# A change to a kernel

A Trainium2 kernel in raw Bass. Each change is traced through the code before it is run; then its result is given, and at the end why.

## The inputs

From the reference program:

~~~python
D_MODEL = 1024
BATCH = 1
SEQ = 256
DEPTH = 2
D_ATTN = 512
ATTN_HEADS = 4
ATTN_QK_DIM = 64
ATTN_V_DIM = 128
Q_BLOCK = 128
REL_BUCKETS = 32
REL_MAX_DISTANCE = 128
SUBLN_EPS = 1e-5
D_HYENA = 512
HYENA_ORDER = 2
HYENA_SHORT_CONV = 3
N_DIRS = 2
FILTER_BANDS = 16
FILTER_EMB = 2 * FILTER_BANDS + 1
FILTER_WIDTH = 64
FAST_DECAY_PCT = 0.3
SLOW_DECAY_PCT = 1.5
DECAY_TARGET = 1e-2
NORM_EPS = 1e-6
FILTER_CH = N_DIRS * HYENA_ORDER * D_HYENA
W_IN_COLS = 4 * D_ATTN + 4 * D_HYENA + 2 * D_MODEL
CHUNK = 64
HEAD_DIM = 64
FOX_HEADS = 8
FOX_DIM = FOX_HEADS * HEAD_DIM
GLA_HEADS = 4
GLA_DK = 64
GLA_DV = 128
GLA_QK = GLA_HEADS * GLA_DK
GLA_V = GLA_HEADS * GLA_DV
GLA_RANK = 16
GLA_TAU = 16.0
MIX_WIDTH = FOX_DIM + GLA_V
IN_COLS = 3 * FOX_DIM + FOX_HEADS + 2 * GLA_QK + 2 * GLA_V + GLA_RANK
S5_GROUP = 16
S5_GROUPS = D_MODEL // S5_GROUP
S5_STATE = 64
D_FF = 2816
N_EXPERTS = 8
TOP_K = 2
EXPERT_FF = 2816
N_EVEN = (DEPTH + 1) // 2
N_ODD = DEPTH // 2
EPS = 1e-6
def setup_inputs(seed=0):
    out = dict(first_inputs(seed))
    for name, value in second_inputs(seed + 1).items():
        if name != "x":
            out[name + "_2"] = value
    return out
def setup_inputs(seed=0):
    import zlib
    import numpy as np
    out = dict(_drawn_inputs(seed))
    spreads = {}
    factors = {'conv_b': 8.0,
     'flt_b1': 6.013,
     'flt_b2': 4.48,
     'flt_b3': 4.301,
     'flt_freq': 8.0,
     'e_norm_mix_2': 5.955,
     'e_mod_mix_b_2': 5.137,
     'e_fox_fb_2': 3.648,
     'e_gla_w2_2': 2.721,
     'e_gla_b2_2': 26.849,
     'e_gla_norm_2': 8.0,
     'e_norm_ffn_2': 5.324,
     'e_mod_ffn_b_2': 5.459,
     'o_norm_mix_2': 32.37,
     'o_mod_mix_b_2': 8.0,
     'o_lam_re_2': 64.0,
     'o_lam_im_2': 46.6,
     'o_log_dt_2': 50.728,
     'o_b_re_2': 64.0,
     'o_b_im_2': 64.0,
     'o_c_re_2': 64.0,
     'o_c_im_2': 64.0,
     'o_w_glu_2': 2.738,
     'o_norm_ffn_2': 4.242,
     'o_mod_ffn_b_2': 5.735}
    for name, (base, spread) in spreads.items():
        noise = np.random.default_rng([zlib.crc32(name.encode()), seed]).standard_normal(out[name].shape)
        drawn = base * np.exp(spread * noise) if base else spread * noise
        out[name] = __import__('jax').numpy.asarray(drawn.astype(out[name].dtype))
    for name, factor in factors.items():
        out[name] = (out[name] * factor).astype(out[name].dtype)
    return out
~~~

## The kernel

This version passes the check below. Parts that the changes do not touch are left out, as marked.

~~~python
from contextlib import ExitStack
import numpy as np
import concourse.bass as bass
from concourse import mybir
P = 128
D = 1024
KT = D // P
S = 256
TT = S // P
DEPTH = 2
FF = 2816
FFC = FF // 256
EXPERTS = 8
CH = 4096
CHF = 6144
RING = 4
# ... lines 17 to 31 left out
    0, 8, 40, 48, 50, 51, 52, 308, 308, 436, 500, 532, 564)
E_MB = 596
# ... lines 34 to 41 stand in the diff
MOD_CHUNKS = 12
GROUPS_1 = 36 + MOD_CHUNKS + MOD_CHUNKS // 2
MODS = 4
LOADS = [("w", c) for c in range(4)]
for _c in range(MOD_CHUNKS):
    LOADS += [("m", _c), ("w", 4 + _c)]
LOADS_1 = len(LOADS)
def layer_steps():
    g = [("proj", c, h) for c in range(CHUNKS_1) for h in range(4 if c in (PA, PH) else 2)]
    after = {
        0: [("f_sine", 0, 0)],
        1: [("f_sine", 1, 0)],
        2: [("f_sine", 2, 0), ("turn", 0, 0)],
        3: [("f_out", 0, 0)],
        4: [("f_out", 1, 0)],
# ... lines 57 to 84 left out
GROUP = {step: n for n, step in enumerate(s for s in STEPS if s[0] in ("proj", "mod", "modmul"))}
assert len(GROUP) == GROUPS_1
LOAD_END = [max(n for (name, c, _), n in GROUP.items() if name == {"w": "proj", "m": "modmul"}[kind] and c == chunk) + 1
            for kind, chunk in LOADS]
# ... lines 89 to 97 stand in the diff
    after = {1: [("gate", 0)], 5: [("fscore", 0)]}
    stage = [[("fscore", h)] for h in range(1, 8)] + [[]] * 3
# ... lines 100 to 127 left out
def model(nc, a, out):
    ctx = ExitStack()
    with ctx:
        def sb(name, n):
            return ctx.enter_context(nc.sbuf_tensor(name, [P, n], F32))
        bank = [ctx.enter_context(nc.psum_tensor(f"bank{i}", [P, 512], F32)) for i in range(8)]
        arena = sb("arena", 48128)
        vec = sb("vec", V_N)
        ev = sb("ev", E_N)
        cst = sb("cst", C_N)
        mods = sb("mods", 8 * 3 * MODS)
        small = sb("small", 96)
        crep = sb("crep", KT * 32)
        itab = ctx.enter_context(nc.sbuf_tensor("itab", [P, ITEMS + 1], mybir.dt.int32))
        def view(at, *shape):
            n = int(np.prod(shape))
            assert at + n <= 48128, (at, shape)
            v = arena[:, at:at + n]
            if len(shape) == 1:
                return v
            names = "abcde"[:len(shape)]
            return v.rearrange(f"p ({' '.join(names)}) -> p {' '.join(names)}",
                               **{c: k for c, k in zip(names, shape)})
        ring = [view(CH * i, CH) for i in range(RING)]
        ringf = [view(CHF * i, CHF) for i in range(RING)]
        LOW = RING * CH
        x = view(RING * CHF, TT, D)
        hT = view(RING * CHF + 2048, KT, S)
        W = RING * CHF + 4096
        ident = cst[:, C_ID:C_ID + P]
        revid = cst[:, C_REV:C_REV + P]
        ones = cst[:, C_ONE:C_ONE + P]
# ... lines 160 to 220 left out
        glr = view(LOW + 5504, S)
        rst = view(LOW + 5760, 512)
# ... lines 223 to 228 stand in the diff
        ftmp = view(W + 6144, 512)
        finb = view(W + 7168, D)
# ... lines 231 to 234 left out
        gsel = view(W + 8560, TT, 8)
        cnt = view(W + 8576, 4, 8)
# ... lines 237 to 246 stand in the diff
        vpr = view(W + 6144, 2, 2, 2, S)
        wz = view(W + 8192, 2, 2, S)
# ... lines 249 to 257 left out
        names = """x_landed cst_landed ev_landed row_landed row_ps row_ready row_stored biasr_landed
# ... lines 259 to 264 left out
                macc_used ffw_landed gm_landed cmk_landed gb_in gb_ps gb_ready
                gla_ps gla_act gla_in gla_done cl_ready fsc_ps fsc_ready fpr_ready fw_ready ft_ps fpt_ready fva_ps
# ... lines 267 to 277 stand in the diff
            return eng.value_load(itab[0:1, ITEMS:ITEMS + 1], min_val=EXPERTS, max_val=ITEMS - 1)
        @block.sync
        def _(sp):
            sp.dma_start(cst[:, :], a["consts"]).then_inc(sm["cst_landed"], 16)
            sp.dma_start(x, a["x"].rearrange("b (t p) d -> p (b t) d", p=P)).then_inc(sm["x_landed"], 16)
            sp.wait_ge(sm["row_stored"], 16)
            sp.dma_start(ring[0], a["w12"][0]).then_inc(landed[0], 16)
            sp.dma_start(ev[:, :], a["vec2"]).then_inc(sm["ev_landed"], 16)
            sp.wait_ge(sm["biasr_landed"], 16 * 8)
            for r in range(1, RING):
                sp.dma_start(ring[r], a["w12"][r]).then_inc(landed[r], 16)
            with sp.Fori(0, DEPTH) as l:
                for n in range(RING, LOADS_1 + RING):
                    sp.wait_ge(sm["grp_ps"], l * GROUPS_1 + LOAD_END[n - RING])
                    kind, c = LOADS[n] if n < LOADS_1 else ("w", CHUNKS_1 + n - LOADS_1)
                    src = a["w12"][l * CHUNKS_1 + c] if kind == "w" else a["modw"][l * MOD_CHUNKS + c]
                    sp.dma_start(ring[n % RING], src).then_inc(landed[n % RING], 16)
                    if LOADS[n - RING] == ("w", GH1):
                        sp.dma_start(postb, a["post_norm"][l].partition_broadcast(P)).then_inc(sm["post_landed"], 16)
            for n in range(RING, CHUNKS_2):
                sp.wait_ge(sm["grp_ps"], G2 + 2 * (n - RING + 1))
                sp.dma_start(ring[n % RING], a["w12"][DEPTH * CHUNKS_1 + n]).then_inc(landed[n % RING], 16)
            for n in range(FFC):
                if n < RING:
                    sp.wait_ge(sm["grp_ps"], G3)
                else:
                    sp.wait_ge(sm["dn_ps"], n - RING + 1)
                sp.dma_start(ringf[n % RING], a["wf"][n]).then_inc(landedf[n % RING], 16)
            sp.wait_ge(sm["dn_ps"], FFC)
            sp.dma_start(bst, a["b5"]).then_inc(sm["b5_landed"], 16)
            sp.dma_start(cst5[:, 0:2], a["c5"]).then_inc(sm["c5_landed"], 16)
            for n in range(6):
# ... lines 310 to 327 stand in the diff
            def norm(n):
                pe.wait_ge(sm["xn_ready"], n + 1)
# ... lines 330 to 344 left out
            with pe.Fori(0, DEPTH) as l:
                for step in STEPS:
# ... lines 347 to 352 left out
                    elif name == "proj":
# ... lines 354 to 357 left out
                        at = PLACE[("w", c)]
# ... lines 359 to 376 left out
                        elif c in (PA, PH):
                            y_in = yaT if c == PA else hx2T
                            for j in range(2):
                                for k in range(4):
                                    col = k * D + (2 * h + j) * P
                                    ins = mm(bank[b][:, j * S:(j + 1) * S], w[:, col:col + P], y_in[:, k, :],
                                             start=(k == 0), stop=(k == 3))
                        else:
                            for j in range(2):
                                for k in range(KT):
                                    col = k * 512 + (2 * h + j) * P
# ... lines 388 to 415 left out
                            pe.sem_inc(sm["pe_passed"], 1)
# ... lines 417 to 420 left out
                            pe.sem_inc(sm["pe_passed"], 1)
# ... lines 422 to 548 left out
            for name, c in EVEN_STEPS:
# ... lines 550 to 577 left out
                elif name == "fval":
# ... lines 579 to 582 left out
                    mm(bank[7][r, 0:S], fv[:, 0, c * 64:(c + 1) * 64], fpT[:, 0:S], start=True, stop=False,
                       skip_group_check=True)
                    mm(bank[7][r, P:S], fv[:, 1, c * 64:(c + 1) * 64], fpT[:, S:S + P], start=False, stop=True,
                       skip_group_check=True).then_inc(sm["fva_ps"], 1)
                elif name == "level":
# ... lines 588 to 594 left out
                    for par in range(2):
                        r = slice(64 * par, 64 * par + 64)
                        for st in range(TT if c < 8 else 1):
                            for pair in range(2):
                                tq = st * P if c < 8 else P
                                at = (st * 2 + pair) * P
# ... lines 601 to 615 left out
                elif name == "gturn":
                    pe.wait_ge(sm["gn_ready"], 1)
                    for h in range(4):
                        for t in range(TT):
# ... lines 620 to 686 stand in the diff
                group(G3 + c, landeds, c // 2, 16, None, 2 * (c % 2))
# ... lines 688 to 694 left out
            for b in range(2):
                pe.wait_ge(free[b], (G3 + 4) // 2)
# ... lines 697 to 715 left out
            for c in range(4, 8):
# ... lines 717 to 720 left out
                for j in range(2):
                    for k in range(KT):
                        col = k * 512 + (2 * (c % 2) + j) * P
                        ins = mm(bank[n % 2][:, j * S:(j + 1) * S], w[:, col:col + P], yT[:, k, :],
                                 start=(k == 0), stop=(k == KT - 1))
                ins.then_inc(sm["grp_ps"], 1)
# ... lines 727 to 735 left out
            ins.then_inc(sm["rt_ps"], 1)
            pe.wait_ge(sm["rt_step"], 2)
            before = cst[:, C_UP:C_UP + P]
            mm(bank[7][:, 0:8], before, selm[:, 0, :], start=True, stop=True)
            mm(bank[7][:, 8:16], before, selm[:, 1, :], start=True, stop=False)
            mm(bank[7][:, 8:16], ones, selm[:, 0, :], start=False, stop=True)
            mm(bank[7][:, 16:24], ones, selm[:, 0, :], start=True, stop=False)
# ... lines 743 to 749 stand in the diff
            F = nc.scalar.activation
# ... lines 751 to 756 left out
            F(biasrow[0:4, :], bank[4][0:4, :], ACT.Copy).then_inc(sm["row_ready"], 1)
            act.wait_ge(sm["row_ready"], 1)
            act.dma_start(a["rows"], biasrow[0:4, :]).then_inc(sm["row_stored"], 16)
# ... lines 760 to 764 left out
            F(crep.rearrange("p (a b) -> p a b", a=KT), ev[:, E_C:E_C + 8].unsqueeze(2).broadcast_to([P, KT, 32]),
              ACT.Silu).then_inc(sm["c_ready"], 1)
            for h in range(4):
                act.wait_ge(sm["bias_ps"], h + 1)
                F(bias[:, h].rearrange("p a b -> p (a b)"), bank[4 + h][:, :], ACT.Copy).then_inc(sm["bias_ready"], 1)
            with act.Fori(0, DEPTH) as l:
# ... lines 771 to 776 left out
                for step in STEPS:
# ... lines 778 to 786 left out
                    elif name == "proj" and c in (Q, K_, V, ZA, ZH, GA0, GA1, GH0, GH1, WO0, WO1):
                        n = GROUP[step]
                        act.wait_ge(sm["grp_ps"], l * GROUPS_1 + n + 1)
                        src, pair = bank[n % 2][:, :], slice(2 * h, 2 * h + 2)
# ... lines 791 to 878 left out
            for name, c in EVEN_STEPS:
                if name == "proj" and c < 12:
                    chunk, h, n = c // 2, c % 2, G2 + c
                    act.wait_ge(sm["grp_ps"], n + 1)
                    src, pair = bank[n % 2][:, :], slice(2 * h, 2 * h + 2)
# ... lines 884 to 896 left out
                elif name == "fweigh":
                    for t in range(TT):
                        if t == 0:
                            act.wait_ge(sm["fsc_ready"], c + 1)
                        at = slice(0, P) if t == 0 else slice(P, 384)
# ... lines 902 to 910 left out
                    F(fpT, bank[6][:, 0:384], ACT.Copy).then_inc(sm["fpt_ready"], 1)
# ... lines 912 to 914 left out
                elif name == "gturn":
                    act.wait_ge(sm["ms_ready"], 3 * DEPTH + 2)
                    F(small[:, 32:40], small[:, 24:32], ACT.Sqrt).then_inc(sm["std_ready"], 1)
            def s5_scalars():
                act.wait_ge(sm["s5_step"], 1)
                link(F(sv[:, 0], ev[:, E_LDT:E_LDT + 32], ACT.Exp))
                F(small[:, 88:89], small[:, 88:89], ACT.Copy).then_inc(sm["s5_act"], 1)
                act.wait_ge(sm["s5_step"], 2)
                link(F(sv[:, 2], sv[:, 1], ACT.Exp))
# ... lines 924 to 945 stand in the diff
            gate_rows(3)
            root(3 * DEPTH + 4)
            for c in range(4):
                n = G3 + c
                act.wait_ge(sm["grp_ps"], n + 1)
# ... lines 951 to 957 left out
            def low_turns(i):
                if i >= 2:
                    act.wait_ge(sm["tb_arg"], i - 1)
                F(sgl[:, i % 2, :], iot, ACT.Copy, scale=sv[:, 11, i:i + 1]).then_inc(sm["low_ready"], 1)
            low_turns(0)
            for i in range(STATE_TILES):
# ... lines 964 to 968 left out
                F(tab[:, i % 4, 0, :], ph[:, 2 * (i % 2) + 1, :], ACT.Sin, scale=-TWO_PI,
                  bias=cst[:, C_HPI:C_HPI + 1]).then_inc(sm["tb_ready"], 1)
# ... lines 971 to 973 left out
            for c in range(4):
                n = G3 + 4 + c
                act.wait_ge(sm["grp_ps"], n + 1)
# ... lines 977 to 980 left out
            act.wait_ge(sm["rt_step"], 1)
# ... lines 982 to 985 left out
            ins.then_inc(sm["rt_act"], 1)
            act.dma_start(finb, a["final"].partition_broadcast(P)).then_inc(sm["fin_landed"], 16)
# ... lines 988 to 997 stand in the diff
            v = nc.vector
# ... lines 999 to 1011 left out
            def norm(n, ms, gain, shift):
# ... lines 1013 to 1016 left out
                for k in range(KT):
                    src = bank[k // 2][:, (k % 2) * S:(k % 2 + 1) * S]
# ... lines 1019 to 1031 left out
            with dve.Fori(0, DEPTH) as l:
                link.restart()
                for step in STEPS:
# ... lines 1035 to 1049 left out
                    elif name == "proj" and c in (HV, HX1, HX2):
# ... lines 1051 to 1053 left out
                        for j in range(2):
                            f = 2 * h + j
                            col = {HV: 0, HX1: 4, HX2: 8}[c] + f
# ... lines 1057 to 1380 left out
            def s5_scalars():
# ... lines 1382 to 1410 left out
                link(v.tensor_tensor(fre, t0, den, ALU.mult))
                link(v.tensor_tensor(t0, sn, lre, ALU.mult))
# ... lines 1413 to 1436 stand in the diff
                for i in range(2):
                    ins = add_gated(bank[2 * t + i][:, :], t, i, ftmp)
# ... lines 1439 to 1441 left out
            dve.wait_ge(sm["x_ready"], DEPTH + 2)
# ... lines 1443 to 1472 left out
            for i in range(STATE_TILES + 1):
                if i < STATE_TILES:
# ... lines 1475 to 1480 left out
                    src = bank[4 + i % 2][:, :].rearrange("p (a b) -> p a b", a=2)
# ... lines 1482 to 1519 left out
            v.tensor_scalar(small[:, 42:44], small[:, 40:42], -1.0, None, ALU.mult).then_inc(sm["rt_step"], 1)
            dve.wait_ge(sm["rt_step"], 1)
            dve.wait_ge(sm["rt_act"], 1)
            before = cst[:, C_LT:C_LT + 64].rearrange("p (a b) -> p a b", a=8)
# ... lines 1524 to 1537 left out
            v.memset(small[0:1, 91:92], 0.0).then_inc(sm["rt_step"], 1)
            dve.wait_ge(sm["rt_step"], 2)
            dve.wait_ge(sm["rt_ps"], 2)
# ... lines 1541 to 1543 left out
            link(v.tensor_copy(cnt[:, 0, :], bank[7][:, 16:24]))
            link(v.tensor_scalar(cnt[:, 1, :], cnt[:, 0, :], SLOTS + 0.5, 1.0, ALU.is_gt, ALU.add))
            for more in range(2, -(-S // SLOTS)):
# ... lines 1547 to 1553 stand in the diff
            ends = cnt[:, 2, :].unsqueeze(1).broadcast_to([P, ITEMS, 8])
            link(v.tensor_tensor(c3, ends, by_item, ALU.is_le))
# ... lines 1556 to 1558 left out
            link(v.tensor_tensor(m3, by_expert, irow[:, 0, :].unsqueeze(2).broadcast_to([P, ITEMS, 8]), ALU.is_equal))
            link(v.tensor_tensor(irow[:, 1, :], iota[:, 0:ITEMS], irow[:, 1, :], ALU.subtract))
            link(v.tensor_scalar(irow[:, 1, :], irow[:, 1, :], float(SLOTS), None, ALU.mult))
            link(v.tensor_scalar(irow[:, 0, :], irow[:, 0, :], EXPERTS - 1.0, None, ALU.min))
            link(v.tensor_copy(itab[:, 0:ITEMS], irow[:, 0, :]))
            v.tensor_copy(itab[:, ITEMS:ITEMS + 1], cnt[:, 2, 7:8]).then_inc(sm["items_ready"], 1)
            dve.wait_ge(sm["items_ready"], 1)
            for t in range(TT):
                for n, of in enumerate((lg, gsel)):
                    link(v.tensor_tensor(w3, m3, of[:, t, :].unsqueeze(1).broadcast_to([P, ITEMS, 8]), ALU.mult))
# ... lines 1569 to 1571 left out
                    else:
                        link(v.tensor_copy(pg[:, :, 2 + t], irow[:, 2, :]))
            def slots(i):
                if not isinstance(i, int):
# ... lines 1576 to 1583 stand in the diff
                for k in range(KT):
                    ins = v.tensor_scalar(hTe[:, k, :], bank[6 + k // 4][:, (k % 4) * SLOTS:(k % 4 + 1) * SLOTS],
                                          small[:, 64 + k:65 + k], mods[:, 72 + k:73 + k], ALU.mult, ALU.add)
                    if k < KT - 1:
                        link(ins)
                ins.then_inc(sm["hte_ready"], 1)
                dve.wait_ge(sm["hte_ready"], i + 1)
            def taken_back(i):
                dve.wait_ge(sm["back_ps"], i + 1)
# ... lines 1593 to 1599 stand in the diff
                ins.then_inc(sm["acc_out"], 1)
                dve.wait_ge(sm["acc_out"], i + 2)
            link(v.memset(moe.rearrange("p a b -> p (a b)"), 0.0))
# ... lines 1603 to 1619 stand in the diff
                for i in range(2):
                    link(add_gated(moe[:, t, i * 512:(i + 1) * 512], t, i, ftmp))
            mean_square(x, 1e-6, 3 * DEPTH + 6)
            dve.wait_ge(sm["fin_landed"], 16)
# ... lines 1624 to 1630 left out
        def _(pool):
            link = Chain(pool, sm["pool_chain"])
            pool.wait_ge(sm["x_ready"], DEPTH + 1)
            link.restart()
            pool.wait_ge(sm["x_ready"], DEPTH + 2)
# ... lines 1636 to 1661 left out
def kernel(**inputs):
# ... lines 1663 to 1692 left out
    for at in (0, 64):
        sel[at:at + 8, 0] = 1.0
        sel[at + 8:at + 16, 1] = -1.0
        for h in range(8):
# ... lines 1697 to 1706 stand in the diff
    for l in range(DEPTH):
        li = 0.8 - 0.6 * _np.exp(-0.3 * l)
        lam = _np.stack([i[k][l] for k in ("lam_q1", "lam_k1", "lam_q2", "lam_k2")], 1)
# ... lines 1710 to 1733 left out
    for at in (0, 8, 64, 72):
# ... lines 1735 to 1746 left out
    for at in (0, 8, 64, 72):
# ... lines 1748 to 1754 left out
    def ff_chunks(gate, up, down):
        cut = lambda w: w.reshape(KT, P, FFC, 256).transpose(2, 1, 0, 3).reshape(FFC, P, 2048)
        return _np.concatenate([cut(gate), cut(up), down.reshape(FFC, 2, P, D).transpose(0, 2, 1, 3).reshape(FFC, P, 2048)],
# ... lines 1758 to 1765 stand in the diff
        for n in range(2):
            z5[n, :, :, n, :] = m[:, n].transpose(1, 0, 2)
        return z5.reshape(P, 1024)
# ... lines 1769 to 1777 left out
    rows = nc.dram_tensor("bias_rows", (4, 512), _mybir.dt.float32, kind="Internal")
# ... lines 1779 to 1785 left out
~~~

## The check

Each version is built for the chip and then run in the instruction-level simulator with its race detector on. The run must end, and the outputs must be finite and agree with the reference within bounds. A version can fail by a data race, a semaphore race, a deadlock, NaN or inf, wrong values, a read of memory that it has not written, or a refusal by the build. The simulator fills memory that was never written with NaN and refuses most reads of bytes that still belong to an earlier tile.

## Change 1, to the kernel above

~~~diff
--- before.py
+++ after.py
@@ -34,8 +34,8 @@
 E_N = 692
 C_ID, C_REV, C_ONE, C_FC, C_FS, C_FCT, C_FST, C_Z, C_TNEG, C_SEL, C_HOT, C_LT, C_HPI = (
     0, 128, 256, 384, 896, 1408, 1920, 2432, 2688, 2690, 2708, 3220, 3284)
-C_UP, C_IOTA = 3285, 3413
-C_N = 3509
+C_UP, C_LM = 3285, 3413
+C_N = 3605
 HV, Q, K_, V, HX1, HX2, ZA, ZH, GA0, GA1, PA, GH0, GH1, PH, WO0, WO1 = range(16)
 CHUNKS_1 = 16
 CHUNKS_2 = 8
@@ -89,9 +89,16 @@
 PLACE = {load: n for n, load in enumerate(LOADS)}
 SLOTS = 96
 ITEMS = 16
-SLOT = [n % RING for n in range(FFC)]
-USES = [SLOT.count(r) for r in range(RING)]
-PREV = [max(m for m in range(FFC) if SLOT[m] == r) for r in range(RING)]
+TOK = 32
+XB = SLOTS // TOK
+XC = 352
+XN = FF // XC
+XH = KT * XC
+WAVES = XN * XB // 4
+JOBS = [[(j // XB, j % XB) for j in range(4 * w, 4 * w + 4)] for w in range(WAVES)]
+FIRST = [c * XB // 4 for c in range(XN)]
+LAST = [(c * XB + XB - 1) // 4 for c in range(XN)]
+FROWS = (P, P, XC - 2 * P)
 G2 = DEPTH * GROUPS_1
 G3 = G2 + 2 * CHUNKS_2
 def even_steps():
@@ -223,6 +230,15 @@
         ffw = view(LOW + 6272, KT, P)
         gateb = view(W + 17408, D)
         gdiag = view(W + 18432, KT, P)
+        wslot = {(u, r): view(XH * ((u * 4 + r + 3) % 8), KT, XC) for u in range(2) for r in range(4)}
+        dslot = [view(W + 10240 + 3072 * r, 3, D) for r in range(2)]
+        xsil = view(W + 2048, XC)
+        xhid = view(W + 2048 + XC, XC)
+        hTb = view(8 * XH, 2, 3, P)
+        ysb = view(RING * CHF + 2048, 2, 512)
+        hTe = view(W + 16384, KT, SLOTS)
+        oneh = view(W + 9216, TT, 2 * SLOTS)
+        ptb = view(W + 9600, 2, S)
         hid = view(W + 2048, 2, 2, S)
         sil = view(W + 3072, 2, S)
         moe = view(W + 4096, TT, D)
@@ -237,10 +253,6 @@
         icmp = view(W + 8640, 3, ITEMS * 8)
         irow = view(W + 9024, 3, ITEMS)
         pg = view(W + 9088, ITEMS, 4)
-        oneh = view(W + 9216, TT, SLOTS)
-        ptb = view(W + 9472, S)
-        hTe = view(W + 9728, KT, SLOTS)
-        ysb = view(W + 10560, D)
         uT = view(W, 8, S)
         yT = view(W + 2048, 8, S)
         sgl = view(W + 4096, 8, S)
@@ -267,11 +279,16 @@
                 fo_out lev_in lev_exp lev_ready lev_ps lev_used go_ps gn_ready gt_ps mix_ready
                 h_ps sil_ready hid_ready dn_ps acc_out b5_landed c5_landed s5_step s5_act c5_ready b5_ready b5_ps
                 b5t_ready sv_used sv_ps cz_ready y_out sy_ps gelu_ready glu_ready tb_arg tb_ready iota_ready
-                w_ready z5_ready rt_ps rt_step rt_act items_ready oh_ready ga_ps hte_ready pt_ps pt_ready ysb_ready back_ps low_ready fin_landed stored absd_ready c_ready pe_passed""".split()
+                w_ready z5_ready rt_ps rt_step rt_act items_ready oh_ready ga_ps hte_ready pt_ps pt_ready ysb_ready back_ps low_ready fin_landed stored absd_ready c_ready pe_passed
+                xg_ps xu_ps xsil_ready xhid_ready xtr_ps xtr_ready xdn_ps""".split()
         sm = {n: ctx.enter_context(nc.semaphore(n)) for n in names}
         landed = [ctx.enter_context(nc.semaphore(f"landed{i}")) for i in range(RING)]
-        landedf, landeds, landedx = ([ctx.enter_context(nc.semaphore(f"landed_{k}{i}")) for i in range(RING)]
-                                     for k in ("ffn", "s5", "experts"))
+        landedf, landeds = ([ctx.enter_context(nc.semaphore(f"landed_{k}{i}")) for i in range(RING)]
+                            for k in ("ffn", "s5"))
+        landedw = {(u, r): (landedf, landed)[u][r] for u, r in wslot}
+        landed_before = {(u, r): 16 * (len(range(r, FFC, RING)) if u == 0 else (DEPTH * LOADS_1 + CHUNKS_2) // RING)
+                         for u, r in wslot}
+        landedd = [ctx.enter_context(nc.semaphore(f"landed_d{r}")) for r in range(2)]
         free = [sm["even_free"], sm["odd_free"]]
         block = ctx.enter_context(nc.Block())
         def items_of(eng):
@@ -310,18 +327,61 @@
                 if n >= RING:
                     sp.wait_ge(sm["grp_ps"], G3 + 2 * (n - RING + 1))
                 sp.dma_start(ring[n % RING], a["w3"][n]).then_inc(landeds[n % RING], 16)
+            def load_gu(i, e, u, c):
+                if c >= 4:
+                    sp.wait_ge(sm[("xg_ps", "xu_ps")[u]], i * WAVES + (LAST[c - 4] + 1))
+                elif not isinstance(i, int):
+                    sp.wait_ge(sm[("xg_ps", "xu_ps")[u]], i * WAVES + (LAST[c + 4] + 1 - WAVES))
+                sp.dma_start(wslot[u, c % 4].rearrange("p a b -> p (a b)"), a["wgu"][e * (2 * XN) + (2 * c + u)])\
+                    .then_inc(landedw[u, c % 4], 16)
+            def load_d(i, e, c):
+                if c >= 2:
+                    sp.wait_ge(sm["xdn_ps"], i * XN + (c - 1))
+                elif not isinstance(i, int):
+                    sp.wait_ge(sm["xdn_ps"], i * XN + (c - 1))
+                sp.dma_start(dslot[c % 2][:, 0:2, :].rearrange("p a b -> p (a b)"), a["wdn"][e * XN + c])\
+                    .then_inc(landedd[c % 2], 16)
+                sp.dma_start(dslot[c % 2][0:FROWS[2], 2, :], a["wdm"][e * XN + c]).then_inc(landedd[c % 2], 16)
+            def early_half(i, e):
+                for u, c in ((0, 0), (1, 0), (0, 1), (1, 1), (0, 2), (0, 3), (1, 2), (1, 3)):
+                    load_gu(i, e, u, c)
+            def late_half(i, e):
+                for u, c in ((0, 4), (1, 4), (0, 5), (1, 5)):
+                    load_gu(i, e, u, c)
+                load_d(i, e, 2)
+                for u, c in ((0, 6), (0, 7), (1, 6), (1, 7)):
+                    load_gu(i, e, u, c)
+                load_d(i, e, 3)
+            sp.wait_ge(sm["grp_ps"], G3 + 8)
+            for u, c in ((0, 0), (0, 1), (1, 0)):
+                load_gu(0, 0, u, c)
+            load_d(0, 0, 0)
+            load_d(0, 0, 1)
             sp.wait_ge(sm["grp_ps"], G3 + 12)
-            for n in range(FFC):
-                if n >= RING:
-                    sp.wait_ge(sm["dn_ps"], FFC + n - RING + 1)
-                sp.dma_start(ringf[SLOT[n]], a["wx"][n]).then_inc(landedx[SLOT[n]], 16)
+            for u, c in ((1, 1), (0, 2), (1, 2), (0, 3), (1, 3)):
+                load_gu(0, 0, u, c)
+            late_half(0, 0)
             sp.wait_ge(sm["items_ready"], 1)
             with sp.Fori(1, items_of(sp)) as i:
+                e0 = sp.value_load(itab[0:1, bass.ds(i - 1, 1)], min_val=0, max_val=EXPERTS - 1)
                 e = sp.value_load(itab[0:1, bass.ds(i, 1)], min_val=0, max_val=EXPERTS - 1)
-                for n in range(FFC):
-                    before = n - RING if n >= RING else PREV[n] - FFC
-                    sp.wait_ge(sm["dn_ps"], i * FFC + (FFC + before + 1))
-                    sp.dma_start(ringf[SLOT[n]], a["wx"][e * FFC + n]).then_inc(landedx[SLOT[n]], 16)
+                load_gu(i, e, 0, 0)
+                load_gu(i, e, 1, 0)
+                load_d(i - 1, e0, 4)
+                load_d(i - 1, e0, 5)
+                load_gu(i, e, 0, 1)
+                load_gu(i, e, 1, 1)
+                load_d(i - 1, e0, 6)
+                for u, c in ((0, 2), (0, 3), (1, 2), (1, 3)):
+                    load_gu(i, e, u, c)
+                load_d(i - 1, e0, 7)
+                load_d(i, e, 0)
+                load_d(i, e, 1)
+                late_half(i, e)
+            n = items_of(sp)
+            e = sp.value_load(itab[0:1, bass.ds(n - 1, 1)], min_val=0, max_val=EXPERTS - 1)
+            for c in range(4, XN):
+                load_d(n - 1, e, c)
         @block.tensor
         def _(pe):
             mm = nc.tensor.matmul
@@ -620,67 +680,114 @@
                             ins = nc.tensor.transpose(bank[4 + h // 2][:, (h % 2) * S + t * P:(h % 2) * S + (t + 1) * P],
                                                       gos[:, t, h * P:(h + 1) * P], ident)
                     ins.then_inc(sm["gt_ps"], 1)
-            def feed_forward(base, e, lands, per_expert):
-                src, N = (hTe, SLOTS) if per_expert else (hT, S)
+            def feed_forward():
                 for c in range(FFC + 1):
                     if c < FFC:
-                        slot = SLOT[c]
-                        pe.wait_ge(lands[slot], e * (16 * USES[slot]) + 16 * (c // RING + 1))
-                        w = ringf[slot]
-                        if per_expert and c == 0:
-                            pe.wait_ge(sm["hte_ready"], e + 1)
+                        pe.wait_ge(landedf[c % RING], 16 * (c // RING + 1))
+                        w = ringf[c % RING]
                         for f in range(2):
-                            if per_expert or c:
-                                pe.wait_ge(sm["hid_ready"], e * (2 * FFC) + (2 * (base + c - 1) + f + 1))
+                            if c:
+                                pe.wait_ge(sm["hid_ready"], 2 * (c - 1) + f + 1)
                             for u in range(2):
                                 for k in range(KT):
                                     col = u * 2048 + k * S + f * P
-                                    ins = mm(bank[4 + f][:, u * N:(u + 1) * N], w[:, col:col + P], src[:, k, :],
+                                    ins = mm(bank[4 + f][:, u * S:(u + 1) * S], w[:, col:col + P], hT[:, k, :],
                                              start=(k == 0), stop=(k == KT - 1))
                             ins.then_inc(sm["h_ps"], 1)
-                    if c == 0 and per_expert:
-                        back(e)
-                        turn_slots(e)
                     if c:
                         d = c - 1
-                        pe.wait_ge(sm["hid_ready"], e * (2 * FFC) + 2 * (base + d + 1))
-                        if d == 0 and per_expert:
-                            pe.wait_ge(sm["acc_out"], e + 2)
-                        if c == FFC and per_expert:
-                            gather(e + 1)
-                        w = ringf[SLOT[d]]
+                        pe.wait_ge(sm["hid_ready"], 2 * (d + 1))
+                        w = ringf[d % RING]
                         for f in range(2):
-                            for t in range(1 if per_expert else TT):
+                            for t in range(TT):
                                 for i in range(2):
                                     col = 4096 + f * D + i * 512
-                                    lhs = hid[:, d % 2, f, t * P:t * P + (SLOTS if per_expert else P)]
-                                    out_rows = bank[2 * t + i][0:SLOTS if per_expert else P, :]
-                                    ins = mm(out_rows, lhs, w[:, col:col + 512],
+                                    ins = mm(bank[2 * t + i][:, :], hid[:, d % 2, f, t * P:t * P + P], w[:, col:col + 512],
                                              start=(d == 0 and f == 0), stop=(d == FFC - 1 and f == 1))
                         ins.then_inc(sm["dn_ps"], 1)
+            def expert(i):
+                def half(u, w):
+                    for c in sorted({c for c, _ in JOBS[w]}):
+                        if FIRST[c] == w:
+                            pe.wait_ge(landedw[u, c % 4], i * 32 + (landed_before[u, c % 4] + 16 * (c // 4 + 1)))
+                    if w:
+                        pe.wait_ge(sm[("xsil_ready", "xhid_ready")[u]], i * WAVES + w)
+                    for k in range(KT):
+                        for j, (c, b) in enumerate(JOBS[w]):
+                            ins = mm(bank[u][32 * j:32 * j + 32, 0:XC], hTe[:, k, TOK * b:TOK * b + TOK],
+                                     wslot[u, c % 4][:, k, :], start=(k == 0), stop=(k == KT - 1), skip_group_check=True)
+                    ins.then_inc(sm[("xg_ps", "xu_ps")[u]], 1)
+                def turn(w):
+                    pe.wait_ge(sm["xhid_ready"], i * WAVES + (w + 1))
+                    if w:
+                        pe.wait_ge(sm["xtr_ready"], i * WAVES + w)
+                    for f, n in enumerate(FROWS):
+                        ins = nc.tensor.transpose(bank[2][0:n, f * P:(f + 1) * P], xhid[:, f * P:f * P + n], ident)
+                    ins.then_inc(sm["xtr_ps"], 1)
+                def down(c):
+                    pe.wait_ge(landedd[c % 2], i * 128 + 32 * (c // 2 + 1))
+                    pe.wait_ge(sm["xtr_ready"], i * WAVES + (LAST[c] + 1))
+                    def one(f, b, n, g):
+                        job = XB * c + b
+                        rows, at = FROWS[f], 32 * (job % 4)
+                        first, last = (c == 0 and (f == 0 or (b == 2 and f == 1))), (
+                            c == XN - 1 and (f == 2 or (b == 2 and f == 1)))
+                        return mm(bank[4 + n][32 * g:32 * g + 32, :], hTb[0:rows, (job // 4) % 2, f, at:at + 32],
+                                  dslot[c % 2][0:rows, f, n * 512:(n + 1) * 512], start=first, stop=last,
+                                  skip_group_check=True)
+                    for f in range(3):
+                        for g in ((0, 1, 2, 3), (1, 3, 0, 2))[c % 2]:
+                            one(f, g % 2, g // 2, g)
+                    for f in range(3):
+                        odd = (3 * c + f) % 2
+                        one(f, 2, 0, 2 + odd)
+                        ins = one(f, 2, 1, odd)
+                    ins.then_inc(sm["xdn_ps"], 1)
+                pe.wait_ge(sm["hte_ready"], i + 1)
+                for w in range(WAVES):
+                    half(0, w)
+                    if w == 0:
+                        back(i)
+                    else:
+                        if w == 1:
+                            pe.wait_ge(sm["acc_out"], i + 2)
+                        turn(w - 1)
+                    half(1, w)
+                    if w == 1:
+                        turn_slots(i)
+                    for c in range(XN):
+                        if LAST[c] == w - 1:
+                            down(c)
+                gather(i + 1)
+                turn(WAVES - 1)
+                for c in range(XN):
+                    if LAST[c] == WAVES - 1:
+                        down(c)
             def back(i):
                 pe.wait_ge(sm["pt_ready"], i + 1)
                 pe.wait_ge(sm["ysb_ready"], i + 1)
                 for t in range(TT):
                     for n in range(2):
-                        ins = mm(bank[2 - 2 * t + n][:, :], ptb[0:SLOTS, t * P:(t + 1) * P],
-                                 ysb[0:SLOTS, n * 512:(n + 1) * 512], start=True, stop=True)
+                        ins = mm(bank[6 - 4 * t + n][:, :], ptb[:, n, t * P:(t + 1) * P], ysb[:, n, :],
+                                 start=True, stop=True)
                 ins.then_inc(sm["back_ps"], 1)
             def gather(i):
                 pe.wait_ge(sm["oh_ready"], i + 1)
                 for j in range(KT):
                     for t in range(TT):
                         ins = mm(bank[6 + j // 4][:, (j % 4) * SLOTS:(j % 4 + 1) * SLOTS], xn[:, t, j * P:(j + 1) * P],
-                                 oneh[:, t, :], start=(t == 0), stop=(t == TT - 1))
+                                 oneh[:, t, 64:64 + SLOTS], start=(t == 0), stop=(t == TT - 1))
                 ins.then_inc(sm["ga_ps"], 1)
             def turn_slots(i):
                 pe.wait_ge(sm["hte_ready"], i + 1)
-                for t in range(TT):
-                    ins = nc.tensor.transpose(bank[6][0:SLOTS, t * P:(t + 1) * P], oneh[:, t, :], ident)
+                for n in range(2):
+                    for t in range(TT):
+                        ins = nc.tensor.transpose(bank[3][:, n * S + t * P:n * S + (t + 1) * P],
+                                                  oneh[:, t, 64 - 64 * n:64 - 64 * n + P], ident)
                 ins.then_inc(sm["pt_ps"], 1)
             gate_rows(2)
             norm(3)
-            feed_forward(0, 0, landedf, False)
+            feed_forward()
             gate_rows(3)
             norm(4)
             for c in range(4):
@@ -743,7 +850,7 @@
             mm(bank[7][:, 16:24], ones, selm[:, 1, :], start=False, stop=True).then_inc(sm["rt_ps"], 1)
             gather(0)
             with pe.Fori(0, items_of(pe)) as i:
-                feed_forward(FFC, i, landedx, True)
+                expert(i)
             back(items_of(pe))
         @block.scalar
         def _(act):
@@ -924,22 +1031,38 @@
                 link(F(sv[:, 6], sv[:, 5], ACT.Sin))
                 link(F(sv[:, 7], sv[:, 5], ACT.Abs))
                 F(sv[:, 7], sv[:, 7], ACT.Sin, scale=-1.0, bias=cst[:, C_HPI:C_HPI + 1]).then_inc(sm["s5_act"], 1)
-            def feed_forward(base, e, N):
+            def feed_forward():
                 for c in range(FFC):
-                    if base == 0 and c == 3:
+                    if c == 3:
                         s5_scalars()
                     for f in range(2):
-                        n = 2 * (base + c) + f
-                        act.wait_ge(sm["h_ps"], e * (2 * FFC) + (n + 1))
-                        if base or c:
-                            act.wait_ge(sm["hid_ready"], e * (2 * FFC) + (n - 1))
-                        F(sil[:, f, 0:N], bank[4 + f][:, 0:N], ACT.Silu).then_inc(sm["sil_ready"], 1)
-                    if base and c == 0:
-                        act.wait_ge(sm["pt_ps"], e + 1)
-                        F(ptb[0:SLOTS, :], bank[6][0:SLOTS, 0:S], ACT.Copy).then_inc(sm["pt_ready"], 1)
+                        n = 2 * c + f
+                        act.wait_ge(sm["h_ps"], n + 1)
+                        if c:
+                            act.wait_ge(sm["hid_ready"], n - 1)
+                        F(sil[:, f, :], bank[4 + f][:, 0:S], ACT.Silu).then_inc(sm["sil_ready"], 1)
+            def expert(i):
+                def turned(w):
+                    act.wait_ge(sm["xtr_ps"], i * WAVES + (w + 1))
+                    link(F(hTb[:, w % 2, 0:2, :].rearrange("p a b -> p (a b)"), bank[2][:, 0:2 * P], ACT.Copy))
+                    F(hTb[0:FROWS[2], w % 2, 2, :], bank[2][0:FROWS[2], 2 * P:3 * P], ACT.Copy).then_inc(sm["xtr_ready"], 1)
+                for w in range(WAVES):
+                    act.wait_ge(sm["xg_ps"], i * WAVES + (w + 1))
+                    if w:
+                        act.wait_ge(sm["xhid_ready"], i * WAVES + w)
+                    F(xsil, bank[0][:, 0:XC], ACT.Silu).then_inc(sm["xsil_ready"], 1)
+                    if w:
+                        turned(w - 1)
+                    if w == 1:
+                        act.wait_ge(sm["pt_ps"], i + 1)
+                        F(ptb.rearrange("p a b -> p (a b)"), bank[3][:, :], ACT.Copy).then_inc(sm["pt_ready"], 1)
+                turned(WAVES - 1)
+                act.wait_ge(sm["xdn_ps"], i * XN + XN)
+                link(F(ysb[:, 0, :], bank[4][:, :], ACT.Copy))
+                F(ysb[:, 1, :], bank[5][:, :], ACT.Copy).then_inc(sm["ysb_ready"], 1)
             gate_rows(2)
             root(3 * DEPTH + 3)
-            feed_forward(0, 0, S)
+            feed_forward()
             act.wait_ge(sm["c5_landed"], 16)
             link(F(cst5[:, 2, :], cst5[:, 0, :], ACT.Copy, scale=-1.0))
             F(cst5[:, 1, :], cst5[:, 1, :], ACT.Copy, scale=-1.0).then_inc(sm["c5_ready"], 1)
@@ -988,10 +1111,7 @@
             act.wait_ge(sm["items_ready"], 1)
             with act.Fori(0, items_of(act)) as i:
                 link.restart()
-                feed_forward(FFC, i, SLOTS)
-                act.wait_ge(sm["dn_ps"], i * FFC + 2 * FFC)
-                link(F(ysb[0:SLOTS, 0:512], bank[0][0:SLOTS, :], ACT.Copy))
-                F(ysb[0:SLOTS, 512:D], bank[1][0:SLOTS, :], ACT.Copy).then_inc(sm["ysb_ready"], 1)
+                expert(i)
             root(3 * DEPTH + 6)
         @block.vector
         def _(dve):
@@ -1413,24 +1533,33 @@
                 link(v.tensor_tensor(t1, cs, lim, ALU.mult))
                 link(v.tensor_tensor(t0, t0, t1, ALU.subtract))
                 link(v.tensor_tensor(fim, t0, den, ALU.mult))
-            def feed_forward(base, e, N):
+            def feed_forward():
                 for c in range(FFC):
-                    if base == 0 and c == 3:
+                    if c == 3:
                         s5_scalars()
-                    if base and c == 5:
-                        slots(e + 1)
-                    if base and c == 1:
-                        taken_back(e)
                     for f in range(2):
-                        n = 2 * (base + c) + f
-                        if (base or c >= 2) and f == 0:
-                            dve.wait_ge(sm["dn_ps"], e * FFC + (base + c - 1))
-                        dve.wait_ge(sm["sil_ready"], e * (2 * FFC) + (n + 1))
-                        v.tensor_tensor(hid[:, c % 2, f, 0:N], sil[:, f, 0:N], bank[4 + f][:, N:2 * N], ALU.mult)\
+                        n = 2 * c + f
+                        if c >= 2 and f == 0:
+                            dve.wait_ge(sm["dn_ps"], c - 1)
+                        dve.wait_ge(sm["sil_ready"], n + 1)
+                        v.tensor_tensor(hid[:, c % 2, f, :], sil[:, f, :], bank[4 + f][:, S:2 * S], ALU.mult)\
                             .then_inc(sm["hid_ready"], 1)
+            def expert(i):
+                for w in range(WAVES):
+                    if w == 0:
+                        taken_back(i)
+                    if w == 3:
+                        slots(i + 1)
+                    dve.wait_ge(sm["xsil_ready"], i * WAVES + (w + 1))
+                    dve.wait_ge(sm["xu_ps"], i * WAVES + (w + 1))
+                    if w:
+                        dve.wait_ge(sm["xtr_ps"], i * WAVES + w)
+                    v.tensor_tensor(xhid, xsil, bank[1][:, 0:XC], ALU.mult).then_inc(sm["xhid_ready"], 1)
+                link(v.tensor_copy(small[:, 46:48], pg.rearrange("p a b -> p (a b)")[:, bass.ds(i * 4 + 2, 2)]))
+                gathered(i + 1)
             gate_rows(2, 1)
             adaptive(3, 3 * DEPTH + 3, 1)
-            feed_forward(0, 0, S)
+            feed_forward()
             dve.wait_ge(sm["gb_ready"], 2)
             dve.wait_ge(sm["dn_ps"], FFC)
             for t in range(TT):
@@ -1547,7 +1676,8 @@
                 link(v.tensor_scalar(cnt[:, 2, :], cnt[:, 0, :], more * SLOTS + 0.5, None, ALU.is_gt))
                 link(v.tensor_tensor(cnt[:, 1, :], cnt[:, 1, :], cnt[:, 2, :], ALU.add))
             link(v.tensor_tensor_scan(cnt[:, 2, :], ones[:, 0:8], cnt[:, 1, :], 0.0, ALU.mult, ALU.add))
-            iota = cst[:, C_IOTA:C_IOTA + SLOTS]
+            places = cst[:, C_LM:C_LM + 2 * SLOTS]
+            iota = cst[:, C_LM + 64:C_LM + 64 + SLOTS]
             c3, m3, w3 = (icmp[:, n].rearrange("p (i e) -> p i e", e=8) for n in range(3))
             by_item = iota[:, 0:ITEMS].unsqueeze(2).broadcast_to([P, ITEMS, 8])
             by_expert = iota[:, 0:8].unsqueeze(1).broadcast_to([P, ITEMS, 8])
@@ -1576,8 +1706,8 @@
                     dve.wait_ge(sm["pt_ps"], i)
                 link(v.tensor_copy(small[:, 76:80], pg.rearrange("p a b -> p (a b)")[:, bass.ds(i * 4, 4)]
                                    if not isinstance(i, int) else pg[:, i, :]))
-                link(v.tensor_scalar(oneh[:, 0, :], iota, small[:, 76:77], None, ALU.is_equal))
-                v.tensor_scalar(oneh[:, 1, :], iota, small[:, 77:78], None, ALU.is_equal).then_inc(sm["oh_ready"], 1)
+                link(v.tensor_scalar(oneh[:, 0, :], places, small[:, 76:77], None, ALU.is_equal))
+                v.tensor_scalar(oneh[:, 1, :], places, small[:, 77:78], None, ALU.is_equal).then_inc(sm["oh_ready"], 1)
                 dve.wait_ge(sm["oh_ready"], i + 1)
             def gathered(i):
                 dve.wait_ge(sm["ga_ps"], i + 1)
@@ -1593,7 +1723,7 @@
                 for t in range(TT):
                     for n in range(2):
                         m = moe[:, t, n * 512:(n + 1) * 512]
-                        ins = v.scalar_tensor_tensor(m, bank[2 - 2 * t + n][:, :], small[:, 46 + t:47 + t], m,
+                        ins = v.scalar_tensor_tensor(m, bank[6 - 4 * t + n][:, :], small[:, 46 + t:47 + t], m,
                                                      ALU.mult, ALU.add)
                         if t + n < 2:
                             link(ins)
@@ -1603,17 +1733,15 @@
             slots(0)
             gathered(0)
             link(v.memset(small[:, 46:48], 0.0))
-            v.memset(ysb, 0.0).then_inc(sm["ysb_ready"], 1)
+            v.memset(ysb.rearrange("p a b -> p (a b)"), 0.0).then_inc(sm["ysb_ready"], 1)
             dve.wait_ge(sm["ysb_ready"], 1)
-            v.memset(ptb, 0.0).then_inc(sm["pt_ready"], 1)
+            v.memset(ptb.rearrange("p a b -> p (a b)"), 0.0).then_inc(sm["pt_ready"], 1)
             dve.wait_ge(sm["pt_ready"], 1)
             v.memset(small[0:1, 91:92], 0.0).then_inc(sm["acc_out"], 1)
             dve.wait_ge(sm["acc_out"], 1)
             with dve.Fori(0, items_of(dve)) as i:
                 link.restart()
-                feed_forward(FFC, i, SLOTS)
-                link(v.tensor_copy(small[:, 46:48], pg.rearrange("p a b -> p (a b)")[:, bass.ds(i * 4 + 2, 2)]))
-                gathered(i + 1)
+                expert(i)
             taken_back(items_of(dve))
             dve.wait_ge(sm["gb_ready"], 4)
             for t in range(TT):
@@ -1697,10 +1825,11 @@
             sel[at + 8 + h, 2 + h] = 1.0
             sel[at + h, 10 + h] = 1.0
     before = _np.tril(_np.ones((8, 8)), -1)[None].repeat(P, 0).reshape(P, 64)
+    late3 = _np.arange(2 * TOK, SLOTS)
     tneg = _np.stack([-lin[:P], -lin[P:]], 1)
     parts = [_np.eye(P), _np.eye(P)[::-1], _np.ones((P, P)), tiles(fc), tiles(fs), tiles(fc.T / S), tiles(fs.T / S),
              tall(z.T.astype(f)), tneg, sel, tall(hot.astype(f)), before, _np.full((P, 1), _np.pi / 2),
-             _np.triu(_np.ones((P, P)), 1), _np.broadcast_to(_np.arange(SLOTS), (P, SLOTS))]
+             _np.triu(_np.ones((P, P)), 1), _np.broadcast_to(_np.concatenate([late3, late3, _np.arange(SLOTS), late3]), (P, 2 * SLOTS))]
     g["consts"] = _np.concatenate([p.astype(f) for p in parts], axis=1)
     assert g["consts"].shape == (P, C_N)
     vecs = []
@@ -1758,8 +1887,12 @@
                                axis=2)
     g["wf"] = ff_chunks(i["e_ffn_gate_2"][0], i["e_ffn_up_2"][0], i["e_ffn_down_2"][0])
     g["w3"] = _np.concatenate([chunks(i[k][0]) for k in ("o_w_in_2", "o_w_glu_2", "o_w_o_2")])
-    g["wx"] = _np.concatenate([ff_chunks(i["o_exp_gate_2"][0, e], i["o_exp_up_2"][0, e], i["o_exp_down_2"][0, e])
-                               for e in range(EXPERTS)])
+    gate, up, down = (i[k][0] for k in ("o_exp_gate_2", "o_exp_up_2", "o_exp_down_2"))
+    g["wgu"] = _np.stack([w.reshape(EXPERTS, KT, P, XN, XC).transpose(0, 3, 2, 1, 4) for w in (gate, up)], 2)\
+        .reshape(EXPERTS * XN * 2, P, XH)
+    down = down.reshape(EXPERTS * XN, XC, D)
+    g["wdn"] = down[:, 0:2 * P].reshape(EXPERTS * XN, 2, P, D).transpose(0, 2, 1, 3).reshape(EXPERTS * XN, P, 2 * D)
+    g["wdm"] = down[:, 2 * P:]
     def blocks(m):
         z5 = _np.zeros((2, 64, STATE_TILES, 2, 16), f)
         m = m.reshape(STATE_TILES, 2, 64, 16)
~~~

### Trace

1. Diff inventory.
   - C_IOTA becomes C_LM and C_N becomes 3605.
   - The SLOT/USES/PREV tables are replaced by TOK, XB, XC, XN, XH, WAVES, JOBS, FIRST, LAST, FROWS.
   - New views: wslot, dslot, xsil, xhid, hTb. ysb, hTe and ptb move; oneh stays at its address and doubles its width.
   - New semaphores: xg_ps to xdn_ps, landed_d0/1. landedx goes; landedf and landed are reused.
   - SP gets load_gu/load_d. PE, ACT and DVE get expert(). FFN loses its parameters. back moves to banks 6,7,2,3 and turn_slots to bank 3.
   - The host gets a 192-wide places table and wgu, wdn, wdm.

2. Constants. XC=352, XN=8, XH=2816, WAVES=6. FIRST=0,0,1,2,3,3,4,5; LAST=0,1,2,2,3,4,5,5. Wave 0 holds chunks 0,0,0,1; wave 5 holds 6,7,7,7. C_LM+192=3605, equal to C_N.

3. Do the views overlap? wslot places eight slots over 0..22528, hTb ends at 23296, x starts at 24576. ysb is 26624..27648, inside hT. From W: xsil 2048..2400, xhid to 2752, moe 4096..6144, pg to 9152, oneh 9216..9600, ptb to 10112, dslot 10240..16384, hTe to 17152, gateb from 17408. These are disjoint. hT was last read by the router; DVE waits `rt_ps` before its ysb memset.

4. SBUF space. The printed tensors add to 192512+14420+2768+384+384+1024+68 = 211560 bytes, against about 208 KiB. That leaves about 1,200 bytes for vec, whose V_N is left out. Growth is 384 bytes, so the total cannot be formed.

5. Early loads after G3+8. Chunks 0 to 3 of w3 are consumed; chunks 4 and 5 sit in ring[0] and ring[1], 0..8192. The three slots loaded are 8448..11264, 11264..14080 and 19712..22528, clear of those. Slots below 8448 wait for G3+12. Do 19712..22528 and W+10240..16384 still hold S5 data? Groups 4 to 7 already read yT, so the state scan is over, but the views and operand lines of the last four groups are left out. No printed line shows a conflict.

6. Landing counts. LOADS_1=28, so each `landed` gets (4+56+4)/4=16 loads, 256. landedf gets 3,3,3,2 loads: 48,48,48,32. Both match landed_before. Per item each slot takes chunks c and c+4, 32 in all. Chunk c+4 waits for the wave that last uses c: c=4 for xg_ps 1, c=7 for 3. For item 1, c=0 waits 6+(3+1-6)=4, after wave 3 ends chunk 4. Two loads on one slot never fly together.

7. landedd receives 32 per chunk from two DMAs and PE waits for the full 32*(c//2+1). Partial increments cannot release that wait, since the earlier chunk was consumed under xdn_ps c-1. Item 1, c=0 waits for 7, meaning down(6) is done; c=1 waits for 8.

8. Can SP and PE lock? SP order for item 0: c=4,5 need waves 0,1; load_d 2 needs down(0), run at w=1; c=6,7 need wave 2; load_d 3 needs down(1), at w=2. PE wave 3 then has chunks 4,5. In SP's iteration 1, gu 0 waits for halves of wave 3, which PE issues before down(2). load_d 4,5 wait xdn 3,4, both at w=3. gu 1 waits for wave 4; load_d 6 for down(4) at w=4; gu 2,3 for wave 5; load_d 7 for down(5) at w=5. down(6),(7) then close the item. The tail after SP's loop supplies chunks 4 to 7 of the last item. No cycle.

9. PE half. Output rows 32j in bank u, K=128, N=352, `start=(k == 0)`. The Trainium skill (PSUM) says a start clears the bank on the written quadrants only, so interleaved jobs do not clear each other. half(0,w) waits xsil_ready w and half(1,w) waits xhid_ready w. At w=0 the previous item's turn(5) waited xhid_ready 6, itself after Silu. Bank 0 of the first item is covered by hte_ready 1, after the router work.

10. turn and turned. Bank 2 gets three transposes. turn(w) waits xtr_ready w; turn(0) waits acc_out i+2, after DVE read back's output. The third writes 96 rows and ACT copies `bank[2][0:FROWS[2], 2 * P:3 * P]` only. hTb and dslot rows 96..127 of f=2 are never written; down reads `[0:rows]`, so never reads them.

11. hTb has two buffers. turned(w) overwrites wave w-2. down for LAST=w-1 may need w-2, but PE issues it before turn(w), and matmuls complete in program order per the Trainium skill (TensorE). ACT waits xtr_ps. Closed, for w=5 as well: its turn follows the loop.

12. down accumulation. Jobs b=0,1 occupy quadrants 0,1 of bank 4 and 2,3 of bank 5. Block 2 alternates quadrants 2,3 of bank 4 and 0,1 of bank 5 by (3c+f)%2. At c=0, f=0 and f=1 start one each, and f=2 adds to the first. At c=7 the parities are 1,0,1, so last falls on f=1 and f=2. Are the split sums rejoined? places is late, late, 0..95, late. Slice 64..192 gives rows 0..95, then 64..95 again, matching bank 4. Slice 0..128 gives 64..95 twice, then 0..63, matching bank 5. back sums both halves over K=128. Correct values.

13. back and ptb. back(i) uses banks 6,7,2,3. hte_ready covers 6,7; ysb_ready i+1 follows turned(5) for bank 2; pt_ready i+1 covers bank 3. ACT rewrites ptb after pt_ps i+1, which PE raises after back(i). Banks 4,5 restart at the next item's w=1, after back waited ysb_ready.

14. DVE. xhid is rewritten under xtr_ps w; at w=0 under `back_ps`, raised after turn(5). slots(i+1) at w=3 waits pt_ps before rewriting oneh. gathered(i+1) writes hTe after ga_ps, and PE's gather follows half(1,5). small[:,46:48] is rewritten only after taken_back(i). PE's gather waits oh_ready raised at DVE w=3, so no cycle.

15. ACT xsil: Silu w waits xhid_ready w; at w=0 turned(5) already followed it. hTb's first copy is linked before the second raises xtr_ready. The ysb copies wait xdn_ps 8.

16. Host layouts. wgu is (E,XN,2,P,KT,XC), indexed e*16+2c+u. wdn holds rows f*128+p for f=0,1, and wdm the last 96. These match dslot. Item 0 is expert 0, since every expert gets at least one item.

17. FFN with e=0: landedf, dn_ps and hid_ready counts reduce to the old base=0 values.

18. Weighing. Every printed hazard closes. The riskiest access is the early load into W+10240..16384 and 19712..22528 after `sp.wait_ge(sm["grp_ps"], G3 + 8)`; that wait closes it against the scan, while the remaining views are unseen. The unseen V_N is a smaller risk. The forecast is a pass.

Verdict before the run: it passes the check (chance of passing: 77 in 100).

### Result

The version failed with a data race.

~~~text
PsumBankConflict: PSUM bank conflict (core 0): PE WRITE(bank6) and the earlier DVE READ(bank6) both use PSUM bank 6, partitions 0-31, and nothing orders them: the earlier instruction is DVE instruction #1386 and engine PE is only synchronized with DVE instructions through #1381.
Prior Instruction I-7639 : DVE TensorScalarPtr wait:S[dve_chain]>=9 out=[dt.float32@arena_set+45344:[[48128, 128], [1, 96]]] in=[dt.float32@bank6_set+288:[[512, 128], [1, 96]], dt.float32@small_set+67:[[96, 128], [1, 1]], dt.float32@mods_set+75:[[96, 128], [1, 1]]] op0=AluOpType.mult reverse0=False op1=AluOpType.add reverse1=False apply_transpose=False is_tensor_scalar_addr=False is_scalar_tensor_tensor=False is_tensor_tensor_scan=False negate_second_output=False  update:S[dve_chain]++1
Current Instruction I-4100 :  PE Matmult wait:S[ysb_ready]>=R[PE_tmp_4096] out=[dt.float32@bank6_set:[[512, 128], [1, 512]]] in=[dt.float32@arena_set+26624:[[48128, 128], [1, 512]], dt.float32@arena_set+38272:[[48128, 128], [1, 128]]] start_tensor_calc=True stop_tensor_calc=True tile_size=(128, 128) tile_position=(0, 0) 
~~~

## Why change 1 failed

Another version passed the same check. Against the failing version (the hunks that bear on the fault; 4 others are left out):

~~~diff
--- before.py
+++ after.py
@@ -758,12 +753,13 @@
                     for c in range(XN):
                         if LAST[c] == w - 1:
                             down(c)
+                turn(WAVES - 1)
                 gather(i + 1)
-                turn(WAVES - 1)
                 for c in range(XN):
                     if LAST[c] == WAVES - 1:
                         down(c)
             def back(i):
+                pe.wait_ge(sm["hte_ready"], i + 1)
                 pe.wait_ge(sm["pt_ready"], i + 1)
                 pe.wait_ge(sm["ysb_ready"], i + 1)
                 for t in range(TT):
~~~

`back` now writes `bank[6 - 4 * t + n]`, so its first matmul starts on bank 6, the bank that `gathered` reads. In the last pass of DVE's `expert`, `gathered(i + 1)` reads bank 6. The reported read, `bank6_set+288` into `arena_set+45344`, is its k=3 slice going to `hTe`. PE leaves the loop and runs `back(items_of(pe))`, which waits only for `pt_ready` and `ysb_ready`. ACT raises the latter after `xdn_ps`. Neither follows the last `hte_ready`. The frontier #1381 is likely the wave-5 `xhid` product, five instructions before #1386.

Inside the loop `expert` opens with `pe.wait_ge(sm["hte_ready"], i + 1)`, so only the call after the loop is bare. The old `back` used banks 2, 3, 0 and 1, so the same trailing call never met bank 6.

The new `pe.wait_ge(sm["hte_ready"], i + 1)` in `back` cures it: `gathered(0)` plus one per item makes items+1 increments. Swapping `turn` and `gather` does not create that order.

The deciding rule is the Trainium skill's PSUM page: engines sharing a bank and quadrant need ordering, and overlap raises `PSUM_COLLISION` (status 1004). The last `hTe` is unused, so a chip's harm would be that error status. The two `down` calls and ACT copies in between make actual overlap unlikely; it was not run.

The trace in hindsight. Step 13 went wrong. It says "back(i) uses banks 6,7,2,3. hte_ready covers 6,7", taking the wait at the head of `expert` as if it belonged to `back`. `back` has two callers. The second, `back(items_of(pe))`, follows the loop, where `expert` no longer runs. Step 14 came close: it set the last `gathered(i+1)` after `ga_ps`, but asked only about `hTe`, not whether anything on PE follows its reads of bank 6. Step 18 then states "Every printed hazard closes", which is false for the same reason.

Three printed pieces showed the fault. The diff changes the index from `2 - 2 * t + n` to `6 - 4 * t + n`. `gathered` reads `bank[6 + k // 4]`. The body of `back` holds just the two waits `pt_ready` and `ysb_ready`. Tracing the last trip and the line after the loop gives N+1 `hte_ready` increments for N items, of which PE has waited for only N.

Recounting the landing totals, slot addresses, quadrant parities and byte sum turned up no other error.

To carry over. When a helper is moved to other PSUM banks, list every call of it, the one after the loop included, and find for each the wait that follows the last reader of the new bank; a wait in the loop body that comes ahead of the last trip's reader does not serve the trailing call.
